# A change to a kernel

A Trainium2 kernel in raw Bass. Each change is traced through the code before it is run; then its result is given, and at the end why.

## The inputs

From the reference program:

~~~python
D_MODEL = 1024
BATCH = 1
SEQ = 512
DEPTH = 2
N_MIXERS = 2
N_LRU = (DEPTH + 1) // 2
N_FOX = DEPTH // 2
D_RNN = D_MODEL
LRU_BLOCKS = 16
LRU_BLOCK_DIM = D_RNN // LRU_BLOCKS
CONV_WIDTH = 4
LRU_C = 8.0
N_HEADS = 16
HEAD_DIM = D_MODEL // N_HEADS
Q_BLOCK = 128
D_FF = 4 * D_MODEL
EPS = 1e-6
NEG_INF = -1e30
N_A = DEPTH // 2
N_B = DEPTH - N_A
HEAD_DIM_2 = 64
N_HEADS_2 = D_MODEL // HEAD_DIM_2
N_META = 16
BLOCK = 128
PAD = BLOCK - N_META
D_DECAY_LORA = max(32, int(round(1.8 * D_MODEL ** 0.5 / 32)) * 32)
D_AAA_LORA = max(32, int(round(1.8 * D_MODEL ** 0.5 / 32)) * 32)
D_MV_LORA = max(32, int(round(1.3 * D_MODEL ** 0.5 / 32)) * 32)
D_GATE_LORA = max(32, int(round(0.6 * D_MODEL ** 0.8 / 32)) * 32)
D_FF_2 = int(math.ceil(8 * D_MODEL / 3 / 256)) * 256
CONV_WIDTH_2 = 3
GN_EPS = 64e-5
RMS_EPS = 1e-6
_drawn_inputs = setup_inputs
def setup_inputs(seed=0):
    out = dict(first_inputs(seed))
    for name, value in second_inputs(seed + 1).items():
        if name != "x":
            out[name + "_2"] = value
    return out
def setup_inputs(seed=0):
    import zlib
    import numpy as np
    out = dict(_drawn_inputs(seed))
    spreads = {}
    factors = {'mix_norm': 3.589,
     'lru_b_r': 4.889,
     'lru_b_i': 3.22,
     'fox_q_gain': 8.0,
     'fox_k_gain': 8.0,
     'norm_mix_g_2': 5.287,
     'norm_ffn_g_2': 5.079,
     'ffn_conv_b_2': 24.083,
     'rw_w1_2': 8.0,
     'rw_w2_2': 8.0,
     'rw_a0_2': 4.724,
     'rw_a1_2': 4.767,
     'rw_a2_2': 4.781,
     'rw_lnx_g_2': 64.0,
     'rw_lnx_b_2': 64.0,
     'kv_norm_g_2': 29.882,
     'final_norm_g_2': 8.089,
     'rw_kk_2': 2.825}
    for name, (base, spread) in spreads.items():
        noise = np.random.default_rng([zlib.crc32(name.encode()), seed]).standard_normal(out[name].shape)
        drawn = base * np.exp(spread * noise) if base else spread * noise
        out[name] = __import__('jax').numpy.asarray(drawn.astype(out[name].dtype))
    for name, factor in factors.items():
        out[name] = (out[name] * factor).astype(out[name].dtype)
    return out
~~~

## The kernel

This version passes the check below. Parts that the changes do not touch are left out, as marked.

~~~python
from contextlib import ExitStack
import concourse.bass as bass
from concourse import mybir
F32 = mybir.dt.float32
ALU = mybir.AluOpType
ACT = mybir.ActivationFunctionType
AX = mybir.AxisListType.X
P = 128
D = 1024
KT = D // P
SEQ = 512
META = 16
TOK = SEQ + META
HEADS = 16
HD = 64
# ... lines 16 to 18 left out
FF = 4096
FF2 = 2816
UP2 = 2 * FF2
CH = 64
NCH = (TOK + CH - 1) // CH
# ... lines 24 to 26 left out
GW = 256
NB = 4
class Psum:
    def __init__(self):
        self.readers = []
        self.base = {}
    def add(self, name, readers):
        self.base[name] = len(self.readers)
        self.readers += readers
# ... lines 36 to 40 left out
        self.base = {}
    def add(self, name, units):
        self.base[name] = len(self.units)
        self.units += units
# ... lines 45 to 48 left out
def tiles(n):
    return (n + P - 1) // P
def plan_product(k, name, src, cols, readers, kc=None):
    rows = src.shape[0]
    nk = tiles(rows)
    kc = kc or min(nk, KC)
    groups = []
    for c0, c1 in cols:
        for c in range(c0, c1, GW):
            groups.append((c, min(GW, c1 - c)))
# ... lines 59 to 67 stand in the diff
            full = min(rows - k0 * P, nkk * P) // P
            if full:
# ... lines 70 to 78 left out
                k.n_used += 1
                free = ("used", k.n_used)
# ... lines 81 to 86 stand in the diff
    u = k.weights.base[name]
    first = True
    for c, w in groups:
        nt = tiles(w)
        for k0 in range(0, nk, kc):
# ... lines 92 to 94 left out
            for j in range(nt):
# ... lines 96 to 99 left out
                for kk in range(nkk):
                    kt = k0 + kk
# ... lines 102 to 108 left out
                if k0 + nkk == nk:
                    mm.then_inc(k.full, 1)
                elif j == nt - 1:
# ... lines 112 to 117 stand in the diff
def take(pe, k, g):
    if g >= NB:
        o = g - NB
        pe.wait_ge(k.read[k.psum.readers[o]], k.psum.read_out(o))
def filled(eng, k, g):
    eng.wait_ge(k.full, g + 1)
def was_read(eng, k, g):
    eng.wait_ge(k.read[k.psum.readers[g]], k.psum.read_out(g))
def freed(k, g, ins):
    ins.then_inc(k.read[k.psum.readers[g]], 1)
def halves(ap):
    return ap.rearrange("p (h n) -> p h n", h=2)
def build(nc, A, out):
    k = K()
    k.nc = nc
    k.A = A
    k.out = out
    k.psum, k.weights, k.products, k.n_used = Psum(), Weights(), {}, 0
    with ExitStack() as ctx:
        def sb(name, shape):
            return ctx.enter_context(nc.sbuf_tensor(name, shape, F32))
        def sem(name):
            return ctx.enter_context(nc.semaphore(name))
        k.sem = sem
        k.pp = [ctx.enter_context(nc.psum_tensor(f"pp{i}", [P, 2, 512], F32)) for i in range(NB)]
        k.bank = [k.pp[i // 2][:, i % 2, :] for i in range(8)]
        k.x = sb("x", [P, KT, TOK])
        k.ident = sb("ident", [P, P])
        k.ones = sb("ones", [P, P])
        k.pair = sb("pair", [P, P])
# ... lines 148 to 150 left out
        k.small = sb("small", [P, 64])
        k.sq = sb("sq", [P, 3, TOK])
        k.rs = sb("rs", [P, TOK])
# ... lines 154 to 157 left out
        k.arena = sb("arena", [P, k.NA])
# ... lines 159 to 163 left out
        def work(at, *shape):
            n = 1
            for s in shape:
                n *= s
            assert at + n <= k.NW, (at, n, k.NW)
            v = k.arena[:, k.w0 + at:k.w0 + at + n]
            if len(shape) == 2:
                v = v.rearrange("p (a b) -> p a b", a=shape[0])
            if len(shape) == 3:
                v = v.rearrange("p (a b c) -> p a b c", a=shape[0], b=shape[1])
            return v
        k.work = work
        k.w_landed = [sem(f"w_landed{i}") for i in range(RING)]
        k.used = sem("w_used")
        k.full = sem("psum_full")
        k.read = {"act": sem("read_by_act"), "dve": sem("read_by_dve")}
        k.loaded = sem("loaded")
        k.made = sem("constants_made")
# ... lines 182 to 187 stand in the diff
        stages = plan(k)
        block = ctx.enter_context(nc.Block())
# ... lines 190 to 219 left out
def link(dve, k, ins):
    k.n_step += 1
    ins.then_inc(k.step, 1)
    dve.wait_ge(k.step, k.n_step)
def param_rows(A):
    rows = []
# ... lines 226 to 252 left out
    at, k.col, copies = 0, {}, []
# ... lines 254 to 256 left out
        done = 0
# ... lines 258 to 270 left out
def pcol(k, name, t=0):
    return k.par[:, k.col[name] + t:k.col[name] + t + 1]
class Stage:
    def __init__(self, pe=None, act=None, dve=None, pool=None, sync=None):
        self.pe, self.act, self.dve, self.pool, self.sync = pe, act, dve, pool, sync
# ... lines 276 to 301 left out
        for p0, p1, t0, t1, w, src in copies:
# ... lines 303 to 343 left out
        def keep(at, op, base, pattern, row, fill=0.0):
# ... lines 345 to 363 left out
def stage_turn_inputs(k):
# ... lines 365 to 367 left out
    gp, gx, gm = (k.psum.base[n] for n in ("params", "x_in", "meta_in"))
# ... lines 369 to 385 left out
    def dve(e):
        filled(e, k, gp)
        link(e, k, e.tensor_copy(k.par[:, 0:512], k.pp[gp % NB][:, 0, :]))
        freed(k, gp, e.tensor_copy(k.par[:, 512:640], k.pp[gp % NB][:, 1, 0:P]))
        for f in range(0, KT, 2):
            filled(e, k, gx + f)
            freed(k, gx + f, e.tensor_copy(halves(k.x[:, f, META:TOK]), k.pp[(gx + f) % NB][:, :, 0:256]))
        filled(e, k, gm)
        freed(k, gm, e.tensor_copy(k.x[:, :, 0:META], k.pp[gm % NB][:, 0, 0:P].rearrange("p (f n) -> p f n", f=KT)))
    def act(e):
        e.wait_ge(k.made, MADE)
        for f in range(1, KT, 2):
# ... lines 398 to 403 stand in the diff
    k.n_norm += 1
    name = f"norm{n}"
    k.psum.add(name, ["act"])
    g = k.psum.base[name]
    W = TOK - t0
    src = k.x_before = list(k.x_ready)
    k.h_base = base = k.n_h
    k.n_h += KT * len(gains)
    outs = outs or [k.h[:, :, 1:TOK + 1]]
    hw = W // 2
    def act(e):
# ... lines 415 to 421 stand in the diff
    def pe(e):
        take(e, k, g)
        for f in range(KT):
            e.wait_ge(k.sq_ready, KT * n + f + 1)
# ... lines 426 to 428 left out
            mm.then_inc(k.sq_used if f < KT - 1 else k.full, 1)
    def dve(e):
        was_read(e, k, g)
        link(e, k, e.reciprocal(k.rs[:, 0:W], k.rs[:, 0:W]))
        for gain, o in zip(gains, outs):
            for f in range(KT):
# ... lines 435 to 465 stand in the diff
    c8 = k.small[:, 0:8]
    nc8 = k.small[:, 8:16]
# ... lines 468 to 470 left out
    def pe(e):
        product(e, k, "lru_x", h_tile(k, t0), h_wait(e, k, hb))
# ... lines 473 to 482 left out
        product(e, k, "lru_gate", h_tile(k, t0), lambda kt: None)
        product(e, k, "lru_out", lambda kt, h: gate[:, kt, h * hw:(h + 1) * hw], lambda kt: e.wait_ge(y_s, kt + 1))
    def act(e):
        was_read(e, k, k.psum.base["params"])
        e.activation(la, lam, ACT.Abs).then_inc(lam_s, 1)
        e.wait_ge(lam_s, 1)
        e.activation(le, la, ACT.Exp, scale=-1.0).then_inc(lam_s, 1)
# ... lines 490 to 498 stand in the diff
                freed(k, g, e.activation(halves(o[:, f, :]), k.pp[g % NB][:, :, 0:hw], ACT.Sigmoid,
                                         bias=pcol(k, b, f)))
        e.wait_ge(lam_s, 5)
        was_read(e, k, gr + 2 * KT - 1)
        for f in range(KT):
            e.activation(T[:, f, :], r[:, f, :], ACT.Tanh, scale=nc8[:, f:f + 1]).then_inc(ta, 1)
# ... lines 505 to 516 stand in the diff
        link(e, k, e.tensor_scalar(le, lam, 0.0, None, ALU.min))
        link(e, k, e.tensor_tensor(le, le, la, ALU.subtract))
        e.tensor_scalar(c8, le, 8.0, None, ALU.mult).then_inc(lam_s, 1)
# ... lines 520 to 526 stand in the diff
                op = e.scalar_tensor_tensor(xc[:, f, :], xb[:, f, j:j + SEQ], pcol(k, f"conv_w{j}", f), xc[:, f, :],
                                            ALU.mult, ALU.add)
                if j < 3:
                    link(e, k, op)
            op.then_inc(conv, 1)
# ... lines 532 to 536 left out
        for f in range(KT):
            e.wait_ge(ta, 2 * f + 2)
            if f:
                e.wait_ge(m2_s, f)
# ... lines 541 to 546 stand in the diff
        scan(KT - 1)
        for f in range(KT):
            e.wait_ge(gelu, f + 1)
            e.tensor_tensor(gate[:, f, :], gate[:, f, :], xc[:, f, :], ALU.mult).then_inc(y_s, 1)
        residual_lru(e)
    def pool(e):
        e.memset(xb[:, :, 0:3], 0.0).then_inc(made, 1)
        for f in range(KT):
            was_read(e, k, gr + 2 * f + 1)
            e.wait_ge(conv, f + 1)
            e.tensor_tensor(i[:, f, :], i[:, f, :], xc[:, f, :], ALU.mult).then_inc(ix_s, 1)
    residual_lru = residual(k, "lru_out", t0)
    return Stage(pe, act, dve, pool)
def stage_mlp(k, l):
    t0, hw = META, SEQ // 2
    hb = k.h_base
    NF = FF // P
# ... lines 564 to 570 stand in the diff
        product(e, k, up, h_tile(k, t0), h_wait(e, k, hb))
# ... lines 572 to 584 stand in the diff
    k.psum.add(name, [readers[j % len(readers)] for j in range(n * len(groups))])
    done = k.psum.base[name]
# ... lines 587 to 591 left out
def product_tokens(pe, k, name, stationary, ready):
    groups, spans, n = k.products[name]
    g, u = k.psum.base[name], k.weights.base[name]
    for c in groups:
        pe.wait_ge(k.w_landed[u % RING], k.weights.landed(u))
        for j, (a, b) in enumerate(spans):
            if j % 2 == 0:
                take(pe, k, g)
            for kt in range(KT):
                ready(kt)
                mm = pe.matmul(k.pp[g % NB][0:b - a, j % 2, 0:GW], stationary(kt, a, b), k.ring[:, u % RING, kt, 0:GW],
                               start=kt == 0, stop=kt == KT - 1)
            if j % 2 or j == len(spans) - 1:
# ... lines 605 to 626 stand in the diff
    w_in, w_out = k.A["fox_w_in"][0], k.A["fox_w_out"][0]
# ... lines 628 to 638 stand in the diff
    plan_product(k, "fox_out", w_out, [(0, D)], "dve")
    NC = 10 * P
    at = 0
    q = k.work(at, KT, 2, SEQ); at += KT * 2 * SEQ
    kT = k.work(at, KT, 2, SEQ); at += KT * 2 * SEQ
    v = k.work(at, 4, D); at += 4 * D
    o = k.work(at, KT, SEQ); at += KT * SEQ
    raw = k.work(at, 4, SEQ)
    sq = k.work(at + 4 * SEQ, 4, SEQ)
    pT = k.work(at, 3, NC)
    pr = k.arena[:, k.h0:k.h0 + 3 * NC].rearrange("p (s n) -> p s n", s=3)
    zf, az, c = o[:, 0, :], o[:, 1, :], o[:, 2, :]
    nm, tot, rt = k.rs[:, 0:64], k.rs[:, 64:128], k.rs[:, 128:192]
    rsq = k.sq
    zero, f_s, c_s, c_put, raw_s, qk_s = (k.sem("fox_" + n) for n in (
# ... lines 654 to 663 left out
    def pe(e):
        product(e, k, "fox_f", h_tile(k, t0), h_wait(e, k, hb))
        def sums(u):
# ... lines 667 to 673 stand in the diff
                mm.then_inc(k.full, 1)
        for u in range(NG):
# ... lines 676 to 681 stand in the diff
            was_read(e, k, g)
        e.wait_ge(qk_s, 3 * KT)
# ... lines 684 to 721 left out
                values((n - 4) // 2)
# ... lines 723 to 735 stand in the diff
                t, g = 2 * u + j, k.psum.base[f"fox_sum{u}"] + j
                filled(e, k, g)
                if t >= 3:
                    need(e, t - 3)
                freed(k, g, e.activation(halves(rsq[:, t % 3, 0:SEQ]), k.pp[g % NB][:, :, 0:hw], ACT.Sqrt,
                                         bias=k.small[:, 40:41], scale=1.0 / HD))
        def need(e, t):
            e.wait_ge(qk_s, t + 1 if t < KT else KT + 2 * (t - KT + 1))
# ... lines 744 to 758 stand in the diff
                for p in range(2):
# ... lines 760 to 766 stand in the diff
                K_ = (i + 1) * P
# ... lines 768 to 770 left out
                e.activation(pr[:, n % 3, c0:c0 + K_], k.bank[bank][:, b0:b0 + K_], ACT.Exp,
                             bias=nm[:, 4 * n + j:4 * n + j + 1], accum_out=tot[:, 4 * n + j:4 * n + j + 1]).then_inc(e_s, 1)
        def copies(n):
            for j, (bank, pairs, c0, c1) in enumerate(turns):
# ... lines 775 to 777 left out
                e.copy(pT[:, n % 3, c0:c1], k.bank[bank][:, 0:c1 - c0]).then_inc(pt_s, 1)
        e.wait_ge(qk_s, 3 * KT)
        for n in range(HEADS + 2):
            if n < HEADS:
                exps(n)
# ... lines 783 to 799 stand in the diff
                link(e, k, e.reciprocal(rsq[:, t % 3, 0:SEQ], rsq[:, t % 3, 0:SEQ]))
                if t < KT:
# ... lines 802 to 804 left out
                    e.scalar_tensor_tensor(q[HD:P, t, 1, :], raw[HD:P, t % 4, :], k.small[HD:P, 42:43],
                                           rsq[HD:P, t % 3, 0:SEQ], ALU.mult, ALU.mult).then_inc(qk_s, 1)
# ... lines 807 to 818 left out
        def scale(n):
            e.wait_ge(e_s, 4 * n + 4)
            link(e, k, e.reciprocal(rt[:, 4 * n:4 * n + 4], tot[:, 4 * n:4 * n + 4]))
            for j, (i, bank, b0, c0) in enumerate(blocks):
                p = pr[:, n % 3, c0:c0 + (i + 1) * P]
                e.tensor_scalar(p, p, rt[:, 4 * n + j:4 * n + j + 1], None, ALU.mult).then_inc(p_s, 1)
        def outs(f):
# ... lines 826 to 836 left out
    def pool(e):
        for g in x_before:
            was_read(e, k, g)
        e.memset(q, 0.0).then_inc(zero, 1)
        e.memset(kT, 0.0).then_inc(zero, 1)
        for p in range(2):
            r = (1 - p) * HD
            e.wait_ge(zero, 2 + p)
            e.memset(q[r:r + 1, :, p, :], 1.0).then_inc(zero, 1)
        e.wait_ge(t_full, 3 * HEADS)
        e.memset(k.h[:, :, 0:1], 0.0).then_inc(zero, 1)
        e.wait_ge(zero, 5)
    x_before = list(k.x_before)
    add = residual(k, "fox_out", t0)
    return Stage(pe, act, dve, pool)
DECAY = 0.6065306597126334
def stage_rwkv_project(k):
    hw = TOK // 2
    hb = k.h_base
    A = k.A
    NG = D // GW
# ... lines 858 to 868 left out
    B = k.psum.base
# ... lines 870 to 1061 left out
    at = 0
# ... lines 1063 to 1089 left out
    def cols(i, f, c, before=0, n=CH):
# ... lines 1091 to 1103 left out
    def narrow(bank, at=0):
# ... lines 1105 to 1455 left out
def stage_rwkv_out(k):
    hw = TOK // 2
# ... lines 1458 to 1462 left out
    B = k.psum.base
# ... lines 1464 to 1466 left out
    rs = k.rw_k
# ... lines 1468 to 1486 left out
    def act(e):
        e.wait_ge(k.rw_done[0], k.rw_done[1])
        for f in range(KT + 1):
            if f < KT:
                g = g_mean(f)
                filled(e, k, g)
                freed(k, g, e.activation(halves(mean[:, f, :]), k.pp[g % NB][:, :, 0:hw], ACT.Copy, scale=1.0 / HD))
                e.wait_ge(d_s, f + 1)
                e.activation(k.rw_v[:, f, :], y[:, f, :], ACT.Square).then_inc(sq_s, 1)
            if f:
                g = g_var(f - 1)
                filled(e, k, g)
                freed(k, g, e.activation(halves(rs[:, f - 1, :]), k.pp[g % NB][:, :, 0:hw], ACT.Sqrt, bias=k.small[:, 41:42],
                                         scale=1.0 / HD))
    def dve(e):
        for f in range(KT + 1):
            if f < KT:
                was_read(e, k, g_mean(f))
                e.tensor_tensor(y[:, f, :], y[:, f, :], mean[:, f, :], ALU.subtract).then_inc(d_s, 1)
            if f:
                was_read(e, k, g_var(f - 1))
                f -= 1
                link(e, k, e.reciprocal(rs[:, f, :], rs[:, f, :]))
                e.wait_ge(sq_s, f + 1)
                link(e, k, e.scalar_tensor_tensor(y[:, f, :], y[:, f, :], pcol(k, "rw_lnx_g", f), rs[:, f, :], ALU.mult, ALU.mult))
                link(e, k, e.scalar_tensor_tensor(y[:, f, :], y[:, f, :], pcol(k, "rw_lnx_b", f), yb[:, f, :], ALU.add, ALU.add))
        for f in range(KT):
            g = B["rw_g2"] + f
            filled(e, k, g)
            freed(k, g, e.tensor_tensor(halves(y[:, f, :]), k.pp[g % NB][:, :, 0:hw], halves(y[:, f, :]), ALU.mult))
            was_read(e, k, g)
        add(e)
    add = residual(k, "rw_o", 0)
    return Stage(pe, act, dve)
def stage_ffn(k, l):
    hw = TOK // 2
    hb = k.h_base
    NF = FF2 // P
    NU = FF2 // GW
    up, down = f"ffn_up{l}", f"ffn_down{l}"
# ... lines 1527 to 1540 stand in the diff
        return 2 * (n // 4) + n % 2 + (NF if n % 4 >= 2 else 0)
    def pe(e):
        product(e, k, up, h_tile(k, 0), h_wait(e, k, hb))
        product(e, k, down, lambda kt, h: hid[:, kt, h * hw:(h + 1) * hw], lambda kt: e.wait_ge(hid_s, kt + 1))
    def act(e):
# ... lines 1546 to 1562 stand in the diff
            o = cv[:, n % R, :]
            link(e, k, e.tensor_scalar(o, ub[:, n % R, 0:TOK], pcol(k, f"ffn_w{l}0", f), pcol(k, f"ffn_b{l}", f), ALU.mult, ALU.add))
            link(e, k, e.scalar_tensor_tensor(o, ub[:, n % R, 1:TOK + 1], pcol(k, f"ffn_w{l}1", f), o, ALU.mult, ALU.add))
            e.scalar_tensor_tensor(o, ub[:, n % R, 2:TOK + 2], pcol(k, f"ffn_w{l}2", f), o, ALU.mult, ALU.add).then_inc(conv, 1)
        add(e)
    def pool(e):
        for g in before:
            was_read(e, k, g)
        e.memset(ub[:, :, 0:2], 0.0).then_inc(pad, 1)
        for f in range(NF):
            e.wait_ge(silu, f + 1)
            n = 4 * (f // 2) + f % 2
            e.wait_ge(conv, n + 3)
            e.tensor_tensor(hid[:, f, :], cv[:, n % R, :], cv[:, (n + 2) % R, :], ALU.mult).then_inc(hid_s, 1)
    add = residual(k, down, 0)
    return Stage(pe, act, dve, pool)
def stage_stick(k):
    hw = TOK // 2
# ... lines 1581 to 1588 stand in the diff
    B = k.psum.base
    kvn = k.kvn
    KP = 5 * P
    NL, NH = 416, 928
    at = KT * TOK
    q = k.work(at, KT, 2, TOK); at += KT * 2 * TOK
    kT = k.work(at, KT, KP); at += KT * KP
# ... lines 1596 to 1607 left out
    zeroed = k.sem("sb_zeroed")
# ... lines 1609 to 1612 left out
    before = list(k.x_before)
# ... lines 1614 to 1616 left out
    def span(t, u):
        n, high = u // 2, u % 2
# ... lines 1619 to 1625 stand in the diff
        e.wait_ge(minus_s, 3)
        e.wait_ge(zeroed, 3)
        def score(n, z, c, b, t0, t1, start=False):
# ... lines 1629 to 1710 left out
                values(n // 2 - 1)
        values(KT - 1)
# ... lines 1713 to 1732 stand in the diff
            e.activation(t, t, ACT.Exp, scale=-1.0).then_inc(e_s, 1)
# ... lines 1734 to 1754 left out
        e.activation(wM[0:META, :], k.bank[6][0:META, 0:2 * P], ACT.Exp).then_inc(wm_s, 1)
        for n in range(HEADS):
# ... lines 1757 to 1759 left out
            weight(2 * n + 1)
# ... lines 1761 to 1768 stand in the diff
            t = span(sp[:, :, :], 2 * (n % 2) + high)
            e.scalar_tensor_tensor(t, zcols(u), 0.0, t, ALU.max, ALU.add).then_inc(sp_s, 1)
        def outs(f):
            e.wait_ge(o_full, f + 2)
            e.tensor_copy(o[:, f, META:TOK], k.bank[6 + f % 2][:, :]).then_inc(o_s, 1)
        e.wait_ge(ln_s, 1)
        e.scalar_tensor_tensor(sM[0:META, :], k.bank[6][0:META, 0:2 * P], 0.0, sM[0:META, :], ALU.max, ALU.add).then_inc(zm_s, 1)
# ... lines 1776 to 1807 left out
            e.tensor_tensor(c1, s[:, 256:512], c2, ALU.add).then_inc(carry_s, 1)
# ... lines 1809 to 1823 stand in the diff
                    s = k.h[:, f, 1 + META + t * P:1 + META + (t + 1) * P]
# ... lines 1825 to 1843 stand in the diff
def mark(k):
# ... lines 1845 to 1850 stand in the diff
    k.xb = k.work(at, KT, SEQ + 4); at += KT * (SEQ + 4)
    k.xc = k.work(at, KT, SEQ); at += KT * SEQ
# ... lines 1853 to 1861 left out
    k.wri_loaded = k.sem("wri_loaded")
    st = [stage_turn_inputs(k)]
    def upto(name, *make):
        if k.stopped:
            return
        for m in make:
# ... lines 1868 to 1885 stand in the diff
    "x", "mix_norm", "mlp_norm", "mlp_w1", "mlp_w2", "lru_w_in", "lru_conv_w", "lru_conv_b", "lru_w_r", "lru_b_r",
# ... lines 1887 to 1907 left out
~~~

## The check

Each version is built for the chip and then run in the instruction-level simulator with its race detector on. The run must end, and the outputs must be finite and agree with the reference within bounds. A version can fail by a data race, a semaphore race, a deadlock, NaN or inf, wrong values, a read of memory that it has not written, or a refusal by the build. The simulator fills memory that was never written with NaN and refuses most reads of bytes that still belong to an earlier tile.

## Change 1, to the kernel above

~~~diff
--- before.py
+++ after.py
@@ -59,9 +59,17 @@
     nt = sum(tiles(w) for _, w in groups)
     if isinstance(readers, str):
         readers = [readers] * nt
-    k.psum.add(name, readers)
+    norm, k.norm_due = k.norm_due, None
+    head = tiles(groups[0][1]) if norm else nt
+    k.psum.add(name, readers[:head])
+    if norm:
+        k.psum.add(norm, ["act"])
+        k.psum.readers += readers[head:]
+    k.norm_in[name] = (norm, head)
     units, done = [], k.psum.base[name]
-    for c, w in groups:
+    for n, (c, w) in enumerate(groups):
+        if norm and n == 1:
+            done += 1
         for k0 in range(0, nk, kc):
             nkk = min(kc, nk - k0)
             copies = []
@@ -81,6 +89,9 @@
             units.append((copies, free))
     k.weights.add(name, units)
     k.products[name] = (rows, nk, kc, groups)
+def tile(k, name, f):
+    norm, head = k.norm_in[name]
+    return k.psum.base[name] + f + (1 if norm and f >= head else 0)
 def product(pe, k, name, rhs, ready, after=None, width=None):
     rows, nk, kc, groups = k.products[name]
     g = k.psum.base[name]
@@ -112,6 +123,9 @@
                     mm.then_inc(k.used, 1)
             u += 1
         g += nt
+        if first and k.norm_in[name][0]:
+            sum_squares(pe, k, k.norm_in[name][0])
+            g += 1
         first = False
         if after:
             after(g)
@@ -182,6 +196,8 @@
         k.masks = sem("chunk_masks_made")
         k.sq_ready = sem("sq_ready")
         k.sq_used = sem("sq_used")
+        k.sq_added = sem("sq_added")
+        k.kvn_ready = sem("kvn_ready")
         k.h_ready = sem("h_ready")
         k.step = sem("dve_step")
         k.stored = sem("stored")
@@ -398,6 +414,7 @@
             filled(e, k, gx + f)
             freed(k, gx + f, e.copy(halves(k.x[:, f, META:TOK]), k.pp[(gx + f) % NB][:, :, 0:256]))
     k.x_ready = [gx + f for f in range(KT)]
+    k.x_name = None
     return Stage(pe, act, dve)
 def stage_norm(k, gains, t0, outs=None):
     n = k.n_norm
@@ -415,7 +432,7 @@
         for f in range(KT):
             was_read(e, k, src[f])
             if f >= 3:
-                e.wait_ge(k.sq_used, (KT - 1) * n + f - 2)
+                e.wait_ge(k.sq_used, f - 2)
             e.activation(k.sq[:, f % 3, 0:W], k.x[:, f, t0:TOK], ACT.Square).then_inc(k.sq_ready, 1)
         filled(e, k, g)
         freed(k, g, e.activation(halves(k.rs[:, 0:W]), k.pp[g % NB][:, :, 0:hw], ACT.Sqrt, bias=k.small[:, 40:41], scale=1.0 / D))
@@ -435,31 +452,117 @@
                 e.scalar_tensor_tensor(o[:, f, t0:TOK], k.x[:, f, t0:TOK], pcol(k, gain, f), k.rs[:, 0:W],
                                        ALU.mult, ALU.mult).then_inc(k.h_ready, 1)
     return Stage(pe, act, dve)
+def sum_squares(pe, k, name):
+    n, hw = k.norms[name]
+    g = k.psum.base[name]
+    take(pe, k, g)
+    pe.wait_ge(k.sq_added, 6 * k.norm_order[name] + 6)
+    for h in range(2):
+        pe.matmul(k.pp[g % NB][:, h, 0:hw], k.ones[:, :], k.sq[:, 2, h * hw:(h + 1) * hw], start=True, stop=False)
+    pe.wait_ge(k.sq_ready, KT * n + KT)
+    for h in range(2):
+        mm = pe.matmul(k.pp[g % NB][:, h, 0:hw], k.ones[:, :], k.sq[:, 1, h * hw:(h + 1) * hw], start=False, stop=True)
+    mm.then_inc(k.full, 1)
+def turn_roots(pe, k, name, spans):
+    g = k.psum.base[name]
+    take(pe, k, g)
+    for t, (a, b) in enumerate(spans):
+        mm = pe.transpose(k.pp[g % NB][0:b - a, t // 4, t % 4 * P:(t % 4 + 1) * P], k.rs[:, a:b], k.ident[:, :])
+    mm.then_inc(k.full, 1)
+def keep_roots(dve, k, name, spans):
+    g = k.psum.base[name]
+    filled(dve, k, g)
+    for t, (a, b) in enumerate(spans):
+        if b - a < P or t == len(spans) - 1:
+            break
+    full = [t for t, (a, b) in enumerate(spans) if b - a == P]
+    op = dve.tensor_copy(k.small[:, 50:50 + len(full)], k.pp[g % NB][:, 0, 0:P * len(full):P])
+    for t, (a, b) in enumerate(spans):
+        if b - a < P:
+            link(dve, k, op)
+            op = dve.tensor_copy(k.small[0:b - a, 50 + t:51 + t], k.pp[g % NB][0:b - a, t // 4, t % 4 * P:t % 4 * P + 1])
+    freed(k, g, op)
+def root(act, k, name):
+    g, hw = k.psum.base[name], k.norms[name][1]
+    filled(act, k, g)
+    freed(k, g, act.activation(halves(k.rs[:, 0:2 * hw]), k.pp[g % NB][:, :, 0:hw], ACT.Sqrt, bias=k.small[:, 40:41],
+                               scale=1.0 / D))
+def stage_scale(k, gains, t0, outs=None, square=False):
+    n = k.n_norm
+    k.n_norm += 1
+    name = f"norm{n}"
+    order = k.norm_order[name] = len(k.norm_order)
+    W = TOK - t0
+    hw = W // 2
+    k.norms[name] = (n, hw)
+    k.norm_due = name
+    src = k.x_before = list(k.x_ready)
+    k.h_base = k.n_h
+    k.n_h += KT
+    outs = outs or [k.h[:, :, 1:TOK + 1]]
+    def scale(e, f):
+        was_read(e, k, src[f])
+        for gain, o, ready in zip(gains, outs, (k.h_ready, k.kvn_ready)):
+            e.tensor_scalar(o[:, f, t0:TOK], k.x[:, f, t0:TOK], pcol(k, gain, f), None, ALU.mult).then_inc(ready, 1)
+    if k.x_name:
+        k.after_tile[k.x_name] = scale
+    made = bool(k.x_name)
+    def act(e):
+        for f in range(KT):
+            was_read(e, k, src[f])
+            if f >= 3:
+                e.wait_ge(k.sq_added, 6 * order + f - 2)
+            e.activation(k.sq[:, f % 2 if f else 2, 0:W], k.x[:, f, t0:TOK], ACT.Square).then_inc(k.sq_ready, 1)
+        if not square:
+            root(e, k, name)
+    def dve(e):
+        if not made:
+            for f in range(KT):
+                scale(e, f)
+        was_read(e, k, k.psum.base[name])
+        link(e, k, e.reciprocal(k.rs[:, 0:W], k.rs[:, 0:W]))
+        if square:
+            link(e, k, e.tensor_tensor(k.rs[:, 0:W], k.rs[:, 0:W], k.rs[:, 0:W], ALU.mult))
+    def pool(e):
+        for f in range(1, KT - 1):
+            e.wait_ge(k.sq_ready, KT * n + f + 1)
+            if f > 1:
+                e.wait_ge(k.sq_added, 6 * order + f - 1)
+            e.tensor_tensor(k.sq[:, 2, 0:W], k.sq[:, 2, 0:W], k.sq[:, f % 2, 0:W], ALU.add).then_inc(k.sq_added, 1)
+    return Stage(None, act, dve, pool)
 def h_tile(k, t0, src=None):
     src = src if src is not None else k.h[:, :, 1:TOK + 1]
     hw = (TOK - t0) // 2
     return lambda kt, h: src[:, kt, t0 + h * hw:t0 + (h + 1) * hw]
 def h_wait(pe, k, base):
     return lambda kt: pe.wait_ge(k.h_ready, base + kt + 1)
-def residual(k, name, t0):
+def residual(k, name, t0, scaled=False):
     g = k.psum.base[name]
     hw = (TOK - t0) // 2
     k.x_ready = [g + f for f in range(KT)]
+    k.x_name = name
     def dve(e):
         for f in range(KT):
             filled(e, k, g + f)
             xf = halves(k.x[:, f, t0:TOK])
-            freed(k, g + f, e.tensor_tensor(xf, k.pp[(g + f) % NB][:, :, 0:hw], xf, ALU.add))
+            y = k.pp[(g + f) % NB][:, :, 0:hw]
+            if scaled:
+                t = halves(k.h[:, f, 1 + t0:1 + TOK])
+                link(e, k, e.tensor_tensor(t, y, halves(k.rs[:, 0:TOK - t0]), ALU.mult))
+                y = t
+            freed(k, g + f, e.tensor_tensor(xf, y, xf, ALU.add))
+            if name in k.after_tile:
+                k.after_tile[name](e, f)
     return dve
 def stage_lru(k):
     t0, hw = META, SEQ // 2
     w_in, w_out = k.A["lru_w_in"][0], k.A["lru_w_out"][0]
     hb = k.h_base
-    plan_product(k, "lru_x", w_in, [(D, 2 * D)], "act")
+    plan_product(k, "lru_x", w_in, [(D, 2 * D)], "dve")
     k.psum.add("lru_ri", ["act"] * (2 * KT))
-    plan_product(k, "lru_gate", w_in, [(0, D)], "act")
+    plan_product(k, "lru_gate", w_in, [(0, D)], "dve")
     plan_product(k, "lru_out", w_out, [(0, D)], "dve")
-    gx, gr, gg = (k.psum.base[n] for n in ("lru_x", "lru_ri", "lru_gate"))
+    gr, gg = (k.psum.base[n] for n in ("lru_ri", "lru_gate"))
     xb, xc, r, i, T, gate = k.xb, k.xc, k.lr, k.li, k.lT, k.lgate
     made, lam_s, conv, ix_s, ta, m2_s, ms_s, gelu, y_s = (k.sem("lru_" + n) for n in (
         "pad", "lam", "conv_ready", "ix_ready", "exp_ready", "m2_ready", "m_ready", "gelu_ready", "y_ready"))
@@ -490,9 +593,6 @@
         e.wait_ge(lam_s, 2)
         e.activation(la, le, ACT.Ln, bias=1.0).then_inc(lam_s, 1)
         for f in range(KT):
-            filled(e, k, gx + f)
-            freed(k, gx + f, e.copy(halves(xb[:, f, 3:3 + SEQ]), k.pp[(gx + f) % NB][:, :, 0:hw]))
-        for f in range(KT):
             for j, (o, b) in enumerate(((r, "b_r"), (i, "b_i"))):
                 g = gr + 2 * f + j
                 filled(e, k, g)
@@ -505,12 +605,10 @@
             e.wait_ge(ta, 2 * f + 1)
             e.activation(r[:, f, :], r[:, f, :], ACT.Exp, scale=c8[:, f:f + 1]).then_inc(ta, 1)
         for f in range(KT):
-            filled(e, k, gg + f)
-            freed(k, gg + f, e.copy(halves(gate[:, f, :]), k.pp[(gg + f) % NB][:, :, 0:hw]))
             e.wait_ge(m2_s, f + 1)
             e.activation(T[:, f, :], T[:, f, :], ACT.Sqrt).then_inc(ms_s, 1)
-        was_read(e, k, gg + KT - 1)
-        for f in range(KT):
+        for f in range(KT):
+            was_read(e, k, gg + f)
             e.activation(gate[:, f, :], gate[:, f, :], ACT.Gelu_apprx_tanh).then_inc(gelu, 1)
     def dve(e):
         e.wait_ge(lam_s, 3)
@@ -520,7 +618,10 @@
         e.tensor_scalar(nc8, le, -8.0, None, ALU.mult).then_inc(lam_s, 1)
         e.wait_ge(made, 1)
         for f in range(KT):
-            was_read(e, k, gx + f)
+            g = tile(k, "lru_x", f)
+            filled(e, k, g)
+            freed(k, g, e.tensor_tensor(halves(xb[:, f, 3:3 + SEQ]), k.pp[g % NB][:, :, 0:hw], halves(k.rs[:, 0:SEQ]), ALU.mult))
+            was_read(e, k, g)
             link(e, k, e.tensor_scalar(xc[:, f, :], xb[:, f, 0:SEQ], pcol(k, "conv_w0", f), pcol(k, "conv_b", f),
                                        ALU.mult, ALU.add))
             for j in range(1, 4):
@@ -541,6 +642,8 @@
             link(e, k, e.tensor_scalar(k.ld[:, :], T[:, f, :], 1.0, None, ALU.add))
             link(e, k, e.reciprocal(k.ld[:, :], k.ld[:, :]))
             e.scalar_tensor_tensor(T[:, f, :], T[:, f, :], 2.0, k.ld[:, :], ALU.mult, ALU.mult).then_inc(m2_s, 1)
+            filled(e, k, gg + f)
+            freed(k, gg + f, e.tensor_tensor(halves(gate[:, f, :]), k.pp[(gg + f) % NB][:, :, 0:hw], halves(k.rs[:, 0:SEQ]), ALU.mult))
             if f >= 2:
                 scan(f - 2)
         scan(KT - 2)
@@ -564,7 +667,6 @@
     up, down = f"mlp_up{l}", f"mlp_down{l}"
     plan_product(k, up, k.A["mlp_w1"][l], [(0, FF)], "act")
     plan_product(k, down, k.A["mlp_w2"][l], [(0, D)], "dve", kc=8)
-    g = k.psum.base[up]
     hid = k.work(0, NF, SEQ)
     squared = k.sem(f"mlp_squared{l}")
     def pe(e):
@@ -572,13 +674,16 @@
         product(e, k, down, lambda kt, h: hid[:, kt, h * hw:(h + 1) * hw], lambda kt: e.wait_ge(squared, kt + 1))
     def act(e):
         for f in range(NF):
-            filled(e, k, g + f)
-            freed(k, g + f, e.activation(halves(hid[:, f, :]), k.pp[(g + f) % NB][:, :, 0:hw], ACT.Relu))
+            g = tile(k, up, f)
+            filled(e, k, g)
+            freed(k, g, e.activation(halves(hid[:, f, :]), k.pp[g % NB][:, :, 0:hw], ACT.Relu))
+            if f == k.norm_in[up][1] - 1:
+                root(e, k, k.norm_in[up][0])
     def pool(e):
         for f in range(NF):
-            was_read(e, k, g + f)
+            was_read(e, k, tile(k, up, f))
             e.tensor_tensor(hid[:, f, :], hid[:, f, :], hid[:, f, :], ALU.mult).then_inc(squared, 1)
-    return Stage(pe, act, residual(k, down, t0), pool)
+    return Stage(pe, act, residual(k, down, t0, True), pool)
 def plan_tokens(k, name, src, cols, spans, readers):
     n = (len(spans) + 1) // 2
     units, groups = [], list(range(cols[0], cols[1], GW))
@@ -605,22 +710,21 @@
                 mm.then_inc(k.full, 1)
                 g += 1
         u += 1
-def read_tokens(k, name, eng, me, v):
+def read_tokens(k, name, eng, me, v, scales):
     groups, spans, n = k.products[name]
     g = k.psum.base[name]
     for c in range(len(groups)):
         for j in range(0, len(spans), 2):
             if k.psum.readers[g] == me:
                 filled(eng, k, g)
-                copy = eng.copy if me == "act" else eng.tensor_copy
-                pair = spans[j:j + 2]
-                rows = [b - a for a, b in pair]
-                if len(pair) == 2 and rows[0] == rows[1]:
-                    freed(k, g, copy(v[0:rows[0], j:j + 2, c * GW:(c + 1) * GW], k.pp[g % NB][0:rows[0], :, 0:GW]))
-                else:
-                    for h, m in enumerate(rows):
-                        op = copy(v[0:m, j + h, c * GW:(c + 1) * GW], k.pp[g % NB][0:m, h, 0:GW])
-                    freed(k, g, op)
+                for h, (a, b) in enumerate(spans[j:j + 2]):
+                    m = b - a
+                    o, i, by = v[0:m, j + h, c * GW:(c + 1) * GW], k.pp[g % NB][0:m, h, 0:GW], scales[0:m, j + h:j + h + 1]
+                    if me == "act":
+                        op = eng.activation(o, i, ACT.Copy, scale=by)
+                    else:
+                        op = eng.tensor_scalar(o, i, by, None, ALU.mult)
+                freed(k, g, op)
             g += 1
 def stage_fox(k):
     t0, hw = META, SEQ // 2
@@ -628,11 +732,13 @@
     hb = k.h_base
     spans = [(META + t * P, META + (t + 1) * P) for t in range(4)]
     NG = 2 * D // GW
-    plan_product(k, "fox_f", w_in, [(3 * D, 3 * D + HEADS)], "act")
+    plan_product(k, "fox_f", w_in, [(3 * D, 3 * D + HEADS)], "dve")
     for u in range(NG):
-        plan_product(k, f"fox_qk{u}", w_in, [(u * GW, (u + 1) * GW)], "act")
+        plan_product(k, f"fox_qk{u}", w_in, [(u * GW, (u + 1) * GW)], "dve")
         if u:
             k.psum.add(f"fox_sum{u - 1}", ["act"] * 2)
+    k.psum.add("fox_roots", ["dve"])
+    rspans = [(t * P, (t + 1) * P) for t in range(4)]
     plan_tokens(k, "fox_v", w_in, (2 * D, 3 * D), spans, ["act", "dve"])
     k.psum.add(f"fox_sum{NG - 1}", ["act"] * 2)
     last_tile = len(k.psum.readers)
@@ -667,7 +773,7 @@
             for j in range(2):
                 t, g = 2 * u + j, k.psum.base[f"fox_sum{u}"] + j
                 take(e, k, g)
-                was_read(e, k, k.psum.base[f"fox_qk{u}"] + j)
+                e.wait_ge(raw_s, t + 1)
                 for h in range(2):
                     mm = e.matmul(k.pp[g % NB][:, h, 0:hw], k.pair[:, :], sq[:, t % 4, h * hw:(h + 1) * hw],
                                   start=True, stop=True)
@@ -676,6 +782,7 @@
             product(e, k, f"fox_qk{u}", h_tile(k, t0), lambda kt: None)
             if u:
                 sums(u - 1)
+        turn_roots(e, k, "fox_roots", rspans)
         product_tokens(e, k, "fox_v", lambda kt, a, b: k.h[:, kt, 1 + a:1 + b], lambda kt: None)
         sums(NG - 1)
         for g in range(last_tile - NB, last_tile):
@@ -723,13 +830,12 @@
         product(e, k, "fox_out", lambda kt, h: o[:, kt, h * hw:(h + 1) * hw],
                 lambda kt: e.wait_ge(o_s, kt + 1 if start_early else KT))
     def act(e):
-        g = k.psum.base["fox_f"]
-        filled(e, k, g)
-        e.activation(halves(az[0:HEADS, :]), k.pp[g % NB][0:HEADS, :, 0:hw], ACT.Abs, bias=k.small[0:HEADS, 48:49]).then_inc(f_s, 1)
-        freed(k, g, e.activation(halves(zf[0:HEADS, :]), k.pp[g % NB][0:HEADS, :, 0:hw], ACT.Identity, bias=k.small[0:HEADS, 48:49]))
-        e.wait_ge(f_s, 1)
+        was_read(e, k, k.psum.base["fox_f"])
+        e.activation(az[0:HEADS, :], zf[0:HEADS, :], ACT.Abs, bias=k.small[0:HEADS, 48:49]).then_inc(f_s, 1)
+        e.activation(zf[0:HEADS, :], zf[0:HEADS, :], ACT.Identity, bias=k.small[0:HEADS, 48:49]).then_inc(f_s, 1)
+        e.wait_ge(f_s, 2)
         e.activation(az[0:HEADS, :], az[0:HEADS, :], ACT.Exp, scale=-1.0).then_inc(f_s, 1)
-        e.wait_ge(f_s, 2)
+        e.wait_ge(f_s, 3)
         e.activation(az[0:HEADS, :], az[0:HEADS, :], ACT.Ln, bias=1.0).then_inc(f_s, 1)
         def roots(u):
             for j in range(2):
@@ -744,15 +850,11 @@
         for u in range(NG):
             for j in range(2):
                 t, g = 2 * u + j, k.psum.base[f"fox_qk{u}"] + j
-                filled(e, k, g)
-                if t >= 4:
-                    need(e, t - 4)
-                e.activation(halves(raw[:, t % 4, :]), k.pp[g % NB][:, :, 0:hw], ACT.Copy).then_inc(raw_s, 1)
+                was_read(e, k, g)
                 if t >= 4:
                     gs = k.psum.base[f"fox_sum{(t - 4) // 2}"] + t % 2
                     e.wait_ge(k.full, gs + 1)
-                e.wait_ge(raw_s, t + 1)
-                freed(k, g, e.activation(halves(sq[:, t % 4, :]), k.pp[g % NB][:, :, 0:hw], ACT.Square))
+                e.activation(sq[:, t % 4, :], raw[:, t % 4, :], ACT.Square).then_inc(raw_s, 1)
             if u == 2:
                 e.wait_ge(c_s, 1)
                 e.wait_ge(zero, 4)
@@ -760,7 +862,8 @@
                     e.dma_start(kT[(1 - p) * HD:(1 - p) * HD + 1, :, p, :], c[p:HEADS:2, :]).then_inc(c_put, 16)
             if u:
                 roots(u - 1)
-        read_tokens(k, "fox_v", e, "act", v)
+        was_read(e, k, k.psum.base["fox_roots"])
+        read_tokens(k, "fox_v", e, "act", v, k.small[:, 50:55])
         roots(NG - 1)
         def exps(n):
             for j, (i, bank, b0, c0) in enumerate(blocks):
@@ -783,17 +886,30 @@
             if 0 <= n - 2 < HEADS:
                 copies(n - 2)
     def dve(e):
-        was_read(e, k, k.psum.base["fox_f"])
-        e.wait_ge(f_s, 3)
+        g = k.psum.base["fox_f"]
+        filled(e, k, g)
+        freed(k, g, e.tensor_tensor(halves(zf[0:HEADS, :]), k.pp[g % NB][0:HEADS, :, 0:hw], halves(k.rs[0:HEADS, 0:SEQ]), ALU.mult))
+        e.wait_ge(f_s, 4)
         link(e, k, e.tensor_scalar(zf[0:HEADS, :], zf[0:HEADS, :], -1.0, 0.0, ALU.mult, ALU.max))
         link(e, k, e.tensor_tensor(zf[0:HEADS, :], zf[0:HEADS, :], az[0:HEADS, :], ALU.add))
         link(e, k, e.memset(az[0:HEADS, :], 1.0))
         e.tensor_tensor_scan(c[0:HEADS, :], az[0:HEADS, :], zf[0:HEADS, :], 0.0, ALU.mult, ALU.add).then_inc(c_s, 1)
         e.wait_ge(zero, 4)
         link(e, k, e.tensor_scalar(k.small[:, 42:43], pcol(k, "fox_q_gain"), HD ** -0.5, None, ALU.mult))
+        def take_raw(u):
+            for j in range(2):
+                t, g = 2 * u + j, k.psum.base[f"fox_qk{u}"] + j
+                filled(e, k, g)
+                freed(k, g, e.tensor_tensor(halves(raw[:, t % 4, :]), k.pp[g % NB][:, :, 0:hw], halves(k.rs[:, 0:SEQ]), ALU.mult))
+                was_read(e, k, g)
+        take_raw(0)
         for u in range(NG):
+            if u + 1 < NG:
+                take_raw(u + 1)
             if u == NG - 1:
-                read_tokens(k, "fox_v", e, "dve", v)
+                keep_roots(e, k, "fox_roots", rspans)
+                was_read(e, k, k.psum.base["fox_roots"])
+                read_tokens(k, "fox_v", e, "dve", v, k.small[:, 50:55])
             for j in range(2):
                 t, g = 2 * u + j, k.psum.base[f"fox_sum{u}"] + j
                 was_read(e, k, g)
@@ -1527,14 +1643,13 @@
     cols = []
     for u in range(NU):
         cols += [(u * GW, (u + 1) * GW), (FF2 + u * GW, FF2 + (u + 1) * GW)]
-    plan_product(k, up, k.A["ffn_up_2"][l], cols, "act")
+    plan_product(k, up, k.A["ffn_up_2"][l], cols, "dve")
     plan_product(k, down, k.A["ffn_down_2"][l], [(0, D)], "dve")
-    g0 = k.psum.base[up]
     at = 0
-    hid = k.work(at, NF, TOK); at += NF * TOK
     R = 8
     ub = k.work(at, R, TOK + 2); at += R * (TOK + 2)
     cv = k.work(at, R, TOK); at += R * TOK
+    hid = k.work(at, NF, TOK); at += NF * TOK
     pad, conv, silu, hid_s = (k.sem(f"ffn{l}_" + n) for n in ("pad", "conv_ready", "silu_ready", "hidden_ready"))
     before = list(k.x_before)
     def channel(n):
@@ -1546,17 +1661,16 @@
         def gate(n):
             e.wait_ge(conv, n + 1)
             e.activation(cv[:, n % R, :], cv[:, n % R, :], ACT.Silu).then_inc(silu, 1)
+        for n in range(2 * NF):
+            if n % 4 < 2:
+                gate(n)
+    def dve(e):
         e.wait_ge(pad, 1)
         for n in range(2 * NF):
-            filled(e, k, g0 + n)
-            if n >= R:
-                e.wait_ge(conv, n - R + 1)
-            freed(k, g0 + n, e.copy(halves(ub[:, n % R, 2:TOK + 2]), k.pp[(g0 + n) % NB][:, :, 0:hw]))
-            if n >= 2 and (n - 2) % 4 < 2:
-                gate(n - 2)
-    def dve(e):
-        for n in range(2 * NF):
-            was_read(e, k, g0 + n)
+            g = tile(k, up, n)
+            filled(e, k, g)
+            freed(k, g, e.tensor_tensor(halves(ub[:, n % R, 2:TOK + 2]), k.pp[g % NB][:, :, 0:hw], halves(k.rs[:, :]), ALU.mult))
+            was_read(e, k, g)
             if n >= R:
                 e.wait_ge(hid_s, 2 * ((n - R) // 4) + n % 2 + 1)
             f = channel(n)
@@ -1581,8 +1695,9 @@
     hb = k.h_base
     A = k.A
     spans = [(t * P, min((t + 1) * P, TOK)) for t in range(5)]
-    plan_product(k, "sb_q", A["sb_wq_2"][0], [(0, D)], "act")
-    plan_product(k, "sb_k", A["sb_wk_2"], [(0, D)], "act")
+    plan_product(k, "sb_q", A["sb_wq_2"][0], [(0, D)], "dve")
+    plan_product(k, "sb_k", A["sb_wk_2"], [(0, D)], "dve")
+    k.psum.add("sb_roots", ["dve"])
     plan_tokens(k, "sb_v", A["sb_wv_2"], (0, D), spans, ["act", "dve", "dve"])
     last_tile = len(k.psum.readers)
     plan_product(k, "sb_out", A["sb_wo_2"][0], [(0, D)], "dve")
@@ -1619,7 +1734,8 @@
         return t[:, n, NL:NL + NH] if high else t[:, n, 0:NL]
     def pe(e):
         product(e, k, "sb_q", h_tile(k, 0), h_wait(e, k, hb))
-        product(e, k, "sb_k", h_tile(k, 0, kvn), h_wait(e, k, hb + KT))
+        product(e, k, "sb_k", h_tile(k, 0, kvn), lambda kt: e.wait_ge(k.kvn_ready, kt + 1))
+        turn_roots(e, k, "sb_roots", spans)
         product_tokens(e, k, "sb_v", lambda kt, a, b: kvn[:, kt, a:b], lambda kt: None)
         for g in range(last_tile - NB, last_tile):
             was_read(e, k, g)
@@ -1713,20 +1829,9 @@
         e.wait_ge(o_s, KT + 1)
         product(e, k, "sb_out", lambda kt, h: o[:, kt, h * hw:(h + 1) * hw], lambda kt: None)
     def act(e):
-        e.wait_ge(zeroed, 1)
-        for f in range(KT):
-            g = B["sb_q"] + f
-            filled(e, k, g)
-            for h in range(2):
-                rows = slice(h * HD, (h + 1) * HD)
-                op = e.activation(halves(q[rows, f, h, :]), k.pp[g % NB][rows, :, 0:hw], ACT.Copy, scale=HD ** -0.5)
-            freed(k, g, op)
         e.wait_ge(zeroed, 3)
-        for f in range(KT):
-            g = B["sb_k"] + f
-            filled(e, k, g)
-            freed(k, g, e.copy(halves(kT[:, f, 0:TOK]), k.pp[g % NB][:, :, 0:hw]))
-        read_tokens(k, "sb_v", e, "act", v)
+        was_read(e, k, B["sb_roots"])
+        read_tokens(k, "sb_v", e, "act", v, k.small[:, 50:55])
         def logs(t, z, i):
             e.activation(t, z, ACT.Abs).then_inc(e_s, 1)
             e.wait_ge(e_s, 2 * i + 1)
@@ -1761,8 +1866,25 @@
             if n + 2 < HEADS:
                 soft(2 * n + 4)
     def dve(e):
+        e.wait_ge(zeroed, 1)
+        for f in range(KT):
+            g = tile(k, "sb_q", f)
+            filled(e, k, g)
+            for h in range(2):
+                rows = slice(h * HD, (h + 1) * HD)
+                op = e.scalar_tensor_tensor(halves(q[rows, f, h, :]), k.pp[g % NB][rows, :, 0:hw], HD ** -0.5,
+                                            halves(k.rs[rows, :]), ALU.mult, ALU.mult)
+                if h == 0:
+                    link(e, k, op)
+            freed(k, g, op)
         e.wait_ge(zeroed, 3)
-        read_tokens(k, "sb_v", e, "dve", v)
+        for f in range(KT):
+            g = B["sb_k"] + f
+            filled(e, k, g)
+            freed(k, g, e.tensor_tensor(halves(kT[:, f, 0:TOK]), k.pp[g % NB][:, :, 0:hw], halves(k.rs[:, :]), ALU.mult))
+        keep_roots(e, k, "sb_roots", spans)
+        was_read(e, k, B["sb_roots"])
+        read_tokens(k, "sb_v", e, "dve", v, k.small[:, 50:55])
         def softplus(u):
             n, high = u // 2, u % 2
             e.wait_ge(ln_s, u + 2)
@@ -1809,15 +1931,32 @@
     add = residual(k, "sb_out", 0)
     return Stage(pe, act, dve, pool)
 def stage_store(k):
-    k.psum.add("out", ["dve", "act"] * 2)
+    norm, k.norm_due = k.norm_due, None
+    rspans = [(META + t * P, META + (t + 1) * P) for t in range(4)]
+    if norm:
+        k.psum.add(norm, ["act"])
+        k.psum.add("out", ["act", "act"])
+        k.psum.add("out_roots", ["dve"])
+        k.psum.readers += ["dve", "dve"]
+        at = [0, 1, 3, 4]
+    else:
+        k.psum.add("out", ["act", "act", "dve", "dve"])
+        at = [0, 1, 2, 3]
     g = k.psum.base["out"]
+    by = k.small[:, 50:54]
     src = list(k.x_ready)
     hb = k.h_base
     orow = k.work(0, 4, D)
     fin = STOP is None
     def pe(e):
+        if norm:
+            sum_squares(e, k, norm)
         for t in range(4):
-            take(e, k, g + t)
+            p = g + at[t]
+            if norm and t == 2:
+                e.wait_ge(rooted, 1)
+                turn_roots(e, k, "out_roots", rspans)
+            take(e, k, p)
             for f in range(KT):
                 if fin:
                     e.wait_ge(k.h_ready, hb + f + 1)
@@ -1825,19 +1964,36 @@
                 else:
                     was_read(e, k, src[f])
                     s = k.x[:, f, META + t * P:META + (t + 1) * P]
-                mm = e.transpose(k.pp[(g + t) % NB][:, f // 4, (f % 4) * P:(f % 4 + 1) * P], s, k.ident[:, :])
+                mm = e.transpose(k.pp[p % NB][:, f // 4, (f % 4) * P:(f % 4 + 1) * P], s, k.ident[:, :])
             mm.then_inc(k.full, 1)
+    rooted = k.sem("out_rooted")
+    def act(e):
+        if norm:
+            was_read(e, k, k.psum.base["out_roots"])
+        for t in range(2):
+            p = g + at[t]
+            filled(e, k, p)
+            if norm:
+                op = e.activation(halves(orow[:, t, :]), k.pp[p % NB][:, :, :], ACT.Copy, scale=by[:, t:t + 1])
+            else:
+                op = e.copy(halves(orow[:, t, :]), k.pp[p % NB][:, :, :])
+            freed(k, p, op)
     def dve(e):
-        for t in range(0, 4, 2):
-            filled(e, k, g + t)
-            freed(k, g + t, e.tensor_copy(halves(orow[:, t, :]), k.pp[(g + t) % NB][:, :, :]))
-    def act(e):
-        for t in range(1, 4, 2):
-            filled(e, k, g + t)
-            freed(k, g + t, e.copy(halves(orow[:, t, :]), k.pp[(g + t) % NB][:, :, :]))
+        if norm:
+            e.memset(k.small[:, 56:57], 0.0).then_inc(rooted, 1)
+            keep_roots(e, k, "out_roots", rspans)
+            was_read(e, k, k.psum.base["out_roots"])
+        for t in range(2, 4):
+            p = g + at[t]
+            filled(e, k, p)
+            if norm:
+                op = e.tensor_scalar(halves(orow[:, t, :]), k.pp[p % NB][:, :, :], by[:, t:t + 1], None, ALU.mult)
+            else:
+                op = e.tensor_copy(halves(orow[:, t, :]), k.pp[p % NB][:, :, :])
+            freed(k, p, op)
     def sync(e):
-        for t in range(4):
-            was_read(e, k, g + t)
+        for t in (0, 2, 1, 3):
+            was_read(e, k, g + at[t])
             e.dma_start(k.out[0, t * P:(t + 1) * P, :], orow[:, t, :]).then_inc(k.stored, 16)
         e.wait_ge(k.stored, 64)
     return Stage(pe, act, dve, sync=sync)
@@ -1845,6 +2001,7 @@
     k.rw_tiles = len(k.psum.readers)
 def plan(k):
     k.n_norm = k.n_h = 0
+    k.norm_due, k.norm_in, k.norms, k.norm_order, k.after_tile = None, {}, {}, {}, {}
     k.hold = {}
     plan_params(k)
     at = 0
@@ -1868,18 +2025,18 @@
             st.append(m())
         k.stopped = STOP == name
     k.stopped = False
-    upto("lru", lambda: stage_norm(k, ["mix_norm0"], META), lambda: stage_lru(k))
-    upto("mlp0", lambda: stage_norm(k, ["mlp_norm0"], META), lambda: stage_mlp(k, 0))
-    upto("fox", lambda: stage_norm(k, ["mix_norm1"], META), lambda: stage_fox(k))
-    upto("mlp1", lambda: stage_norm(k, ["mlp_norm1"], META), lambda: stage_mlp(k, 1))
+    upto("lru", lambda: stage_scale(k, ["mix_norm0"], META), lambda: stage_lru(k))
+    upto("mlp0", lambda: stage_scale(k, ["mlp_norm0"], META, square=True), lambda: stage_mlp(k, 0))
+    upto("fox", lambda: stage_scale(k, ["mix_norm1"], META), lambda: stage_fox(k))
+    upto("mlp1", lambda: stage_scale(k, ["mlp_norm1"], META, square=True), lambda: stage_mlp(k, 1))
     upto("rwkv", lambda: stage_norm(k, ["norm_mix0"], 0), lambda: stage_rwkv_project(k),
          lambda: mark(k) or stage_rwkv_chunks(k), lambda: stage_rwkv_out(k))
-    upto("ffn0", lambda: stage_norm(k, ["norm_ffn0"], 0), lambda: stage_ffn(k, 0))
+    upto("ffn0", lambda: stage_scale(k, ["norm_ffn0"], 0), lambda: stage_ffn(k, 0))
     k.kvn = k.work(0, KT, TOK)
-    upto("sb", lambda: stage_norm(k, ["norm_mix1", "kv_norm"], 0, [k.h[:, :, 1:TOK + 1], k.kvn]), lambda: stage_stick(k))
-    upto("ffn1", lambda: stage_norm(k, ["norm_ffn1"], 0), lambda: stage_ffn(k, 1))
+    upto("sb", lambda: stage_scale(k, ["norm_mix1", "kv_norm"], 0, [k.h[:, :, 1:TOK + 1], k.kvn]), lambda: stage_stick(k))
+    upto("ffn1", lambda: stage_scale(k, ["norm_ffn1"], 0), lambda: stage_ffn(k, 1))
     if STOP is None:
-        st.append(stage_norm(k, ["final_norm"], 0))
+        st.append(stage_scale(k, ["final_norm"], 0))
     st.append(stage_store(k))
     return st
 _INS = [
~~~

### Trace

1. Hunks in order.
- `plan_product`/`tile`/`product`: the norm's PSUM tile moves behind the first column group.
- New semaphores `sq_added`, `kvn_ready`, `out_rooted`.
- `stage_norm`: `sq_used` threshold becomes `f - 2`.
- `sum_squares`, `turn_roots`, `keep_roots`, `root`, `stage_scale`: squares summed on Pool in `k.sq`, roots in `k.rs` and `small[50:55]`.
- `residual`: scaled form through `k.h`, plus the `after_tile` hook.
- lru (x, gate), fox (`fox_f`, qk), ffn (`hid` placed after `ub`, `cv`), stick (q, k): evacuation moves to VectorE with `k.rs` multiplied in; mlp, `read_tokens` and store change too.
- `plan`: stage list.

2. Tile numbering. For a 256-wide first group `head = 2`: base+0, base+1, norm at base+2, then the rest at +1 through `tile`. PE does `sum_squares(...)` after the first group and `g += 1`. `done += 1` at `n == 1` agrees. For `fox_f`, width 16, head is 1 and there is one group, so the norm follows it. All names with a due norm are read through `tile`, or only at tile 0 (`fox_f`). The numbering holds.

3. `read_out` counts per engine, so each engine must free in tile order. mlp ACT: tiles 0, 1, then `root` at `f == head - 1`, then 2 onward. fox ACT: norm, sum0..sum6, v, sum7. fox VectorE: `fox_f`, qk0..qk7, roots, v. stick VectorE: q, k, roots, v. store ACT: norm, out0, out1; VectorE: roots, then `g+3`, `g+4`. Each sequence is the planned one.

4. `k.sq` rotation. ACT writes f=0 to slot 2, f=1 to 1, f=2 to 0, f=3 to 1 after `sq_added >= 6*order+1` (f=1 added). f=7 goes to slot 1 after +5, so f=5 has been consumed. Pool adds f=1..6, six increments; f=2 waits for +1. PE waits `6*order+6` for slot 2 and `KT*n+KT` for slot 1. The two halves accumulate in different banks, with `start=True` first on each. Can the next norm overwrite slot 2 early? ACT has executed `root` after `filled` on the previous sum, so no. Fox's use of `rsq` ends before `was_read(e, k, src[f])` for fox_out. Closed.

5. `sq_used`. Only rwkv still calls `stage_norm`, so the semaphore starts at 0 there and `f - 2` is the count. `sq_ready` gains KT in either kind, so `KT * n` stays right.

6. `scale` inside `residual` writes `k.h` while PE still computes later output tiles. lru_out reads `gate`; mlp down reads `hid`; fox_out reads `o`, a work buffer. Fox's `pr` lies over `h`: fox_out's first tile needs all eight `o` slices, hence every transpose of `pr`. The Pool memset touches column 0 alone, outside `1 + t0`. For rw_o and sb_out the placement of `y` and stick's `o` is left out, so overlap there cannot be excluded on the page.

7. `kvn` is written at work offset 0 during ffn0's residual. Its size is 8*528 = 4224 words. `ub` is 8*530 = 4240, so `kvn` lies inside `ub`, not in `hid`, which PE is still reading; the reordered lines do that. The last `ub` reads are ordered by conv, `hid_s` and the filled down tile. `kvn_ready` reaches 8, and `sb_k` waits `kt + 1`. Nothing collides.

8. mlp algebra: relu(rs·u)² = rs²·relu(u)², with rs > 0. `square=True` squares `rs` and `residual(..., True)` multiplies once. The temporary in `h` is free, because the down tile follows all up matmuls on PE. `link` waits for it before the add. Values agree.

9. lru. VectorE reads x tiles with `rs`, waits `was_read`, then convolves. gate tiles are read in the T loop after `m2_s`. Does ACT block on gate? Its Sqrt loop now waits only `m2_s`, and Gelu comes later with `was_read(e, k, gg + f)`. PE can stall at gate tile 4 until VectorE frees tile 0, which needs `ta` from ACT, which needs ri and VectorE's earlier `lam_s` increments. No cycle appears.

10. fox `raw` ring. VectorE: take 0, take 1, process 0, take 2 (t=4, slot 0). Process of t=0 waited for sum0, whose PE matmul waited `raw_s >= 1`, that is ACT's Square of slot 0. VectorE's own read of the slot is earlier, and the linked reciprocal of t=1 waits past it before take 2. PE order qk0, qk1, sum0, qk2: qk2 tile 0 needs qk1 tile 0 freed, done in take 1. At the end, take 7, process 6 (ACT squares 7, then roots 6), then roots and v. No cycle. `f_s`: Abs 1, Identity 2, Exp 3, Ln 4; VectorE waits 4. Consistent.

11. Roots. `rs` is alike on all partitions because of `ones`. The transpose puts token rows on partitions; `0:P*len(full):P` takes columns 0, 128, 256, 384. Stick's fifth span, 16 rows, goes to bank 1 and `small[0:16, 54:55]`. Does fox overwrite `rs` early? Visible `tot` writes follow `qk_s` of 24, and `keep_roots` precedes the last of those on VectorE. Readers of `small` wait `was_read` on the roots tile. Other users of `small[50:57]` in left-out lines are unseen.

12. Operand rules. Each new `tensor_tensor` and `scalar_tensor_tensor` has one PSUM input and one SBUF input, within the limit the Trainium skill's PSUM page sets for VectorE. Row slices 64:128 match on `q`, PSUM and `rs`. Pool touches only SBUF `sq`. All outputs are fp32.

13. ffn. `ub` slot reuse after eight tiles is now within VectorE's queue; the write is followed by `was_read` before the conv. `pad` is posted after Pool's adds, which need only ACT squares; PE's first group needs none of it. It proceeds.

14. store. PE: norm, out0, out1, then `rooted` (after the linked reciprocal), roots, out2 at `g+3`, out3 at `g+4`. `g+4` takes out0's slot; ACT frees it after roots are kept. `rspans` begin at META, matching `rs` with t0=0. `orow` is 4096 words inside old `ub`, clear of `hid`. The four store DMAs total 64.

15. One more tile, `fox_roots`, shifts later slots by one. `start_early` and the bank choices of fox and rwkv are left out; fox's PE reads back the last four tiles before using raw banks, and `mark` records the tile count. Nothing printed depends on the old parity.

16. Weighing: no fault follows from the printed lines. The riskiest access is `scale` writing `kvn` and `h` under a running output product; for `kvn` the new place of `hid = k.work(at, NF, TOK)` closes it, and for `h` the filled tile after the consumer products does. The remaining danger is a data race should a left-out buffer such as rwkv's `y` lie in `h`. The forecast is a pass.

Verdict before the run: it passes the check (chance of passing: 77 in 100).

### Result

The version passed the check. It also gave the right result on a Trainium2 chip.

## Why change 1 passed

A near version failed with a data race:

~~~text
RaceCondition: Single-core race (core 0)
READ(arena) without proper synchronization with prior op WRITE(arena) which is Activation instruction #74, but this READ is only synchronized with Activation instructions through #73.
Prior Instruction I-13480 : ACT Activation wait:S[psum_full]>=52 out=[dt.float32@arena_set+15496:[[44232, 128], [1, 512]]] in=[dt.float32@pp3_set:[[1024, 128], [512, 2], [1, 256]], 0, 1, 0] func=ActivationFunctionType.Relu  update:S[read_by_act]++1
[cut]
~~~

From that version to this one (the hunks that bear on the fault; 5 others are left out):

~~~diff
--- before.py
+++ after.py
@@ -483,4 +483,9 @@
             op = dve.tensor_copy(k.small[0:b - a, 50 + t:51 + t], k.pp[g % NB][0:b - a, t // 4, t % 4 * P:t % 4 * P + 1])
     freed(k, g, op)
+def root(act, k, name):
+    g, hw = k.psum.base[name], k.norms[name][1]
+    filled(act, k, g)
+    freed(k, g, act.activation(halves(k.rs[:, 0:2 * hw]), k.pp[g % NB][:, :, 0:hw], ACT.Sqrt, bias=k.small[:, 40:41],
+                               scale=1.0 / D))
 def stage_scale(k, gains, t0, outs=None, square=False):
     n = k.n_norm
@@ -509,7 +514,6 @@
                 e.wait_ge(k.sq_added, 6 * order + f - 2)
             e.activation(k.sq[:, f % 2 if f else 2, 0:W], k.x[:, f, t0:TOK], ACT.Square).then_inc(k.sq_ready, 1)
-        g = k.psum.base[name]
-        filled(e, k, g)
-        freed(k, g, e.activation(halves(k.rs[:, 0:W]), k.pp[g % NB][:, :, 0:hw], ACT.Sqrt, bias=k.small[:, 40:41], scale=1.0 / D))
+        if not square:
+            root(e, k, name)
     def dve(e):
         if not made:
@@ -674,4 +678,6 @@
             filled(e, k, g)
             freed(k, g, e.activation(halves(hid[:, f, :]), k.pp[g % NB][:, :, 0:hw], ACT.Relu))
+            if f == k.norm_in[up][1] - 1:
+                root(e, k, k.norm_in[up][0])
     def pool(e):
         for f in range(NF):
~~~

The easiest place to break is the count behind `was_read`. `freed` only increments one semaphore per reading engine, and `was_read` waits for a total (`read_out`), so an engine must free its tiles in planned order. The MLP plan puts two up tiles, then the norm, then the remaining up tiles on ACT. The passing version keeps that order: `stage_scale` calls `root` only under `if not square:`, and the MLP's `act` calls it at `if f == k.norm_in[up][1] - 1:`.

The near version freed the norm in the norm stage, ahead of up tile 0. That increment met the count planned for tile 0. Pool's `was_read` then passed, and its square likely read `hid` without being ordered after the Relu. The message fits: the read is synchronized through #73, likely the norm's root, while the Relu is #74. Its wait, `S[psum_full]>=52`, means tile 51, and 51 mod 4 gives pp3. Counting the tiles (10 inputs, 9 for `lru_x` with its norm, 16, 8, 8) makes 51 the first MLP up tile. The message's reader is cut, so Pool is likely.

The other scaled norms precede products read first by `"dve"` or, in the store, are planned ahead of the `out` tiles, so the early root is in order there. The rule comes from the code.

The trace in hindsight. The forecast was right. Step 3 decided it: it checked ACT's freeing order as tiles 0, 1, then `root` at `f == head - 1`, which is where the near version differs. Step 15 is false in "shifts later slots by one": `fox_roots` adds one tile, but `sb_roots` adds a second ahead of `sb_v` and `out_roots` a third ahead of the last two output tiles, and the first column group of a product with a scaled norm now comes one place earlier, ahead of that norm. The conclusion there survives, since the printed direct bank use in stick follows `was_read` of the last four tiles. Step 12 is false in "has one PSUM input and one SBUF input" for each new operation: the squaring of `k.rs`, Pool's add into `k.sq` and the final add of the scaled residual read SBUF alone; the limit of one PSUM input still holds. Steps 6, 11 and 15 rested partly on left-out lines: where rwkv's `y` and stick's `o` lie, other users of `small`, and `start_early`. The pass with the race detector on, and the right result on the chip, settle these doubts for this build.

To carry over. When a tile's reader is moved among stages and a shared per-engine counter marks tiles as read, compare that engine's actual order of frees with the planned order: a free made early meets the wait meant for another tile.
